# A change to a kernel

A Trainium2 kernel in raw Bass for eight cores. Each change is traced through the code before it is run; then its result is given, and at the end why.

## The inputs

From the reference program:

~~~python
D_MODEL = 1024
BATCH = 8
SEQ = 2048
DEPTH = 1
DEC_BATCH = 128
DEC_SEQ = 8
MIX_WIDTH = D_MODEL
GLA_WIDTH = MIX_WIDTH // 2
CONV_CH = MIX_WIDTH - GLA_WIDTH
GLA_HEADS = 4
GLA_DV = GLA_WIDTH // GLA_HEADS
GLA_DK = GLA_DV // 2
GLA_KW = GLA_HEADS * GLA_DK
GATE_RANK = 16
GATE_NORM = 16.0
GLA_CHUNK = 16
CONV_K = 3
D_FF = 4 * D_MODEL
N_MOD = 6
EPS = 1e-6
IN_SIZES = (GLA_KW, GLA_KW, GLA_WIDTH, GATE_RANK, GLA_WIDTH, CONV_CH, CONV_CH, CONV_CH)
D_IN_PROJ = 2 * GLA_KW + 2 * GLA_WIDTH + GATE_RANK + 3 * CONV_CH
def setup_inputs(seed: int = 0) -> dict:
    key = jax.random.key(seed)
    ks = jax.random.split(key, 24)
    nrm = lambda k, s, sc: jax.random.normal(k, s, jnp.float32) * sc
    return {
        "x_prompt": nrm(ks[0], (BATCH, SEQ, D_MODEL), 1.0),
        "x_sample": nrm(ks[1], (DEC_BATCH, DEC_SEQ, D_MODEL), 1.0),
        "state_gla": nrm(ks[2], (DEPTH, DEC_BATCH, GLA_HEADS, GLA_DK, GLA_DV), 0.3),
        "state_conv": nrm(ks[3], (DEPTH, DEC_BATCH, CONV_K - 1, CONV_CH), 1.0),
        "c_prompt": nrm(ks[4], (BATCH, D_MODEL), 1.0),
        "c_sample": nrm(ks[5], (DEC_BATCH, D_MODEL), 1.0),
        "w_ada": nrm(ks[6], (DEPTH, D_MODEL, N_MOD * D_MODEL), 0.5 * D_MODEL ** -0.5),
        "b_ada": nrm(ks[7], (DEPTH, N_MOD * D_MODEL), 0.02),
        "norm1_g": 1.0 + nrm(ks[8], (DEPTH, D_MODEL), 0.02),
        "w_in": nrm(ks[9], (DEPTH, D_MODEL, D_IN_PROJ), D_MODEL ** -0.5),
        "w_gate_up": nrm(ks[10], (DEPTH, GATE_RANK, GLA_KW), GATE_RANK ** -0.5),
        "b_gate": nrm(ks[11], (DEPTH, GLA_KW), 0.02),
        "gla_norm_g": 1.0 + nrm(ks[12], (DEPTH, GLA_WIDTH), 0.02),
        "w_conv": nrm(ks[13], (DEPTH, CONV_K, CONV_CH), CONV_K ** -0.5),
        "w_out": nrm(ks[14], (DEPTH, MIX_WIDTH, D_MODEL), MIX_WIDTH ** -0.5),
        "norm2_g": 1.0 + nrm(ks[15], (DEPTH, D_MODEL), 0.02),
        "w_up": nrm(ks[16], (DEPTH, D_MODEL, D_FF), D_MODEL ** -0.5),
        "w_down": nrm(ks[17], (DEPTH, D_FF, D_MODEL), D_FF ** -0.5),
        "final_g": 1.0 + nrm(ks[18], (D_MODEL,), 0.02),
    }
~~~

## The kernel

This version passes the check below. Parts that the changes do not touch are left out, as marked.

~~~python
from contextlib import ExitStack
import numpy as np
import ml_dtypes
import concourse.bass as bass
import concourse.mybir as mybir
from concourse.bass_utils import run_bass_kernel_spmd
F32 = mybir.dt.float32
BF16 = mybir.dt.bfloat16
AF = mybir.ActivationFunctionType
ALU = mybir.AluOpType
EPS = 1e-6
NCORES = 8
D = 1024
DIN = 3088
DFF = 4096
NE = 8
ESZ = DFF // NE
NT = 17
LAST = NT - 1
NX = 5
NB = 4
SPOS = 9
LAG = 3
NBLK = 9
NU = NBLK * NE
DT = NT + 4
VECS = (1, 0, 2, 4, 3, 5)
VEC_SLOT = {0: 0, 1: 1, 3: 2, 4: 3}
ADA_SLOT = (0, 1, 2, 0, 1, 2, 1, 2, 0, 1, 2, 0)
ADA_USE = [ADA_SLOT[:j + 1].count(ADA_SLOT[j]) for j in range(12)]
MOD_AT = {6: 6, 7: 7, 8: 9, 9: 8, 10: 10, 12: 11}
def V(apobj, dims):
    return bass.AP(apobj.tensor, apobj.offset, [list(apobj.ap[0])] + [list(d) for d in dims])
C_BG, C_WC, C_NG, C_GG, C_BA, C_EP, C_ES, C_SMT = 0, 2, 14, 30, 34, 82, 210, 338
NCF = 354
CB_ID, CB_MP, CB_MS, CB_SP, CB_SS = 0, 128, 256, 384, 640
NCB = 896
# ... lines 38 to 54 left out
def row_of(i):
    return i if i < SPOS else i - 1
def block_tiles(b):
    return [j for j in (2 * b, 2 * b + 1) if j < NT]
SEL_IN = {5: (10, 0), 6: (10, 1), 7: (11, 0), 8: (11, 1)}
def evac_after(u):
    d = u - LAG
    return d // NE if d >= 0 and d % NE == NE - 1 else None
def norms_in(u):
    b, e = u // NE, u % NE
    first, second = (2, 6) if b else (6, 7)
    if e in (first, second) and b + 1 < NBLK:
        j = 2 * (b + 1) + (e == second)
        if j < NT:
            return [NT + j]
    return []
def x_slot(n):
    return n if n < 7 else (n - 7) % NX
def x_use(n):
    return len([m for m in range(n + 1) if x_slot(m) == x_slot(n)])
def late_outs(k):
    return {5: (0, 1, None), 6: (2, 3, 4)}.get(k, (k - 2 if k > 6 else None, None, None))
def pe_order():
    yield "bT", 0
    yield "bT", 1
    yield "mod", 0
    yield "bT", 2
    yield "bT", 3
    for j in (1, 2, 3):
        yield "mod", j
    yield "bgz", 0
    yield "v", 0
    yield "bgu", 0
    yield "bgu", 1
    for j in (1, 2, 3):
        yield "v", j
    for m in range(4):
        yield "bqk", m
    yield "r", 0
    yield "r", 1
    yield "att", 0
    yield "r", 2
# ... lines 97 to 187 left out
            for n in norms_in(u):
                if n < DT:
                    yield "T", n
        if u in SEL_IN:
            yield "sel", SEL_IN[u]
        yield "down", u - LAG
def block_size(u):
    return 128 * len(block_tiles(u // NE))
def fills_of(u):
    return 4 * block_size(u) // 512
BANK = {"gz": 0, "gu": 0, "mod": 0, "v": 1, "oT": 1, "C": 2, "r": 3,
        "att": 4, "o": 4, "qk": 5, "kT": 5, "kv": 5, "B": 6, "T": 7, "H": 7}
UPS = (0, 1, 6, 7)
FIRST = (2, 3, 6, 7, 0)
def bank_uses():
    used, fills = {}, [0] * 8
    ring = [0]
    ring_first = [0]
    def use(key, bank):
        fills[bank] += 1
        used[key] = (bank, fills[bank])
    def next_up():
        ring[0] += 1
        return UPS[(ring[0] - 1) % 4]
    for what, i in pe_order():
        if what in ("bgz", "bgu", "bqk", "bH", "bC", "bB") or (what in ("v", "r") and i < NB) or (what == "mod" and i in (4, 5)):
            use((what, i), FIRST[ring_first[0] % 5])
            ring_first[0] += 1
        elif what == "mod" and i < 4:
            use(("mod", i), (0, 2, 3, 0)[i])
        elif what == "bT":
            if i == NB - 1:
                for q in range(4):
                    use(("bT", q), 4 + q)
        elif what == "T":
            bank = 7 if i != NT else 2
# ... lines 224 to 247 left out
def build_program():
    nc = bass.Bass("TRN2", target_bir_lowering=False)
    def din(name, shape, dt=F32):
        return nc.dram_tensor(name, list(shape), dt, kind="ExternalInput").ap()
    def dout(name, shape):
        return nc.dram_tensor(name, list(shape), F32, kind="ExternalOutput").ap()
# ... lines 254 to 258 left out
    w_ada = din("w_ada", [12, 128, 4096])
    b_row = din("b_ada_row", [1, 6 * D])
    w_vgd = din("w_in_vg", [128, 8 * 528])
# ... lines 262 to 275 left out
    x1d = nc.dram_tensor("x1_spill", [NT * 128, D], F32, kind="Internal").ap()
    U = bank_uses()
    with ExitStack() as es:
        E = es.enter_context
        def sb(name, shape, dt=F32):
            return E(nc.sbuf_tensor(name, list(shape), dt))
        def sem(name):
            return E(nc.semaphore(name))
        wmix = sb("wmix", [128, 4224 + 5 * 4096 + 8192], BF16)
        wpre = sb("wpre", [128, 6 * 4096], BF16)
        late = sb("late", [128, 4096])
        w_vg = wmix[:, 0:4224].rearrange("p (k n) -> p k n", k=8)
# ... lines 288 to 302 left out
        cst_f = sb("cst_f", [128, NCF])
# ... lines 304 to 307 left out
        modT = sb("modT", [128, 4, 8, 17])
        G = [sb("G_p", [128, D]), sb("G_s", [128, D])]
        modc = [sb(f"modc{i}", [18, 512]) for i in range(2)]
# ... lines 311 to 345 left out
        hTb = h2b.rearrange("p (k t) -> p k t", k=8)
# ... lines 347 to 360 left out
        def flat(t):
            return t[:, :, :].rearrange("p a b -> p (a b)")
        aT = [flat(hT[0]), flat(hT[1]), flat(za).bitcast(BF16), flat(zb).bitcast(BF16), flat(hin).bitcast(BF16)]
        pb = [E(nc.psum_tensor(f"pb{i}", [128, 512], F32)) for i in range(8)]
        pbb = [p[:, :].bitcast(BF16) for p in pb]
        ident_b = cst_b[:, CB_ID:CB_ID + 128]
        in_cst, in_cst2, in_cT, in_brow, in_us = sem("in_cst"), sem("in_cst2"), sem("in_cT"), sem("in_b_row"), sem("in_u_s")
        in_ada = [sem(f"in_ada{i}") for i in range(3)]
        in_vg, in_H, in_C, in_r, in_B, in_qk = [sem(f"in_w_{n}") for n in ("vg", "H", "C", "r", "B", "qk")]
        in_wo = sem("in_w_out")
        in_up = [sem(f"in_up{e}") for e in range(NE)]
        in_dn = [sem(f"in_dn{e}") for e in range(NE)]
        in_x = [sem(f"in_x{i}") for i in range(NX + 2)]
        in_xfirst = [sem(f"in_xfirst{i}") for i in range(NB + 1)]
        out_x = [sem(f"out_x{i}") for i in range(NX + 2)]
        in_sg, in_fg = sem("in_sg"), sem("in_fg")
        out_gs, out_cs, out_cp, out_gp = sem("out_glas"), sem("out_convs"), sem("out_convp"), sem("out_glap")
        full = [sem(f"bank_full{i}") for i in range(8)]
        free = [sem(f"bank_free{i}") for i in range(8)]
        cleared, nbg_neg, c_exp, c_sig, c_silu = [sem(n) for n in ("cleared", "nbg_neg", "c_exp", "c_sig", "c_silu")]
        modpost, qm_clear = sem("modpost"), sem("qm_clear")
# ... lines 382 to 388 left out
        qm_ready, qm_read, km_ready, sg_cast, sg_ready = [sem(n) for n in ("qm_ready", "qm_read", "km_ready", "sg_cast", "sg_ready")]
# ... lines 390 to 396 left out
        CONSTS_IN = 16 * 3
        def mod_bc(slot):
            return V(modT[:, slot, 0, 1:2], [[17, 8], [1, 16], [0, 8]])
        def by_seq(v):
            return v.rearrange("p (k s t) -> p k s t", k=8, s=16)
        def part(i):
            return slice(128 * i, 128 * (i + 1))
        def h_dst(n, kc):
            if n < NB:
                return hTb[:, kc, part(n)]
            if n < NT:
                return hT[n % 2][:, kc, :]
            j = n - NT
            return h2T[(j // 2) % 2][:, kc, (j % 2) * 128:(j % 2 + 1) * 128]
        def v_of(i):
            return v_b4[:, 512 * i:512 * (i + 1)] if i < NB else v_bf[i % 2]
        def sr_of(i):
            return f5[:, 512 * i:512 * (i + 1)] if i < NB else sr[i % 2]
        def er_of(i):
            return flat(hin) if i < NB and i % 2 else er[:, :]
        def mix_of(i, kc):
            return mixTb[:, kc, part(i)] if i < NB else mixT[i % 2][:, kc, :]
        def qin_of(i, hh):
            return qinb[hh][:, :, part(i)] if i < NB else qinz[hh]
        def kin_of(i):
            return kinb[:, :, part(i)] if i < NB else kin
        def eq_last(i, c):
            t = 512 * c + 128 * i + 127
            return eqb[:, t:t + 1] if i < NB else eq[i % 2][:, c, 127:128]
        def gates(i):
            return 1 if i < NB else i - NB + 2
        def qins(i):
            return 2 * (i - NB + 1)
        def conv_no(i):
            return i - NB + 1
        U_SHIFTS = LAST - NB + 1
        def h2_tile(j):
            return h2T[(j // 2) % 2][:, :, (j % 2) * 128:(j % 2 + 1) * 128]
        def transposed(n):
            return in_T[n % 2], 16 * len([m for m in range(DT, n + 1) if m % 2 == n % 2])
        def h2_count(j):
            return len([m for m in range(DT - NT, j + 1) if m != SPOS])
        RELU = {}
        FILLS = [(u, f) for u in range(NU) for f in range(fills_of(u))]
        for u, f in FILLS:
            RELU[u, f] = len(RELU) + 1
        def tensor_program(pe):
            def filled(key):
                pe.wait_ge(full[U[key][0]], U[key][1])
            def emptied(key):
                pe.wait_ge(free[U[key][0]], U[key][1])
            def take(key):
                b, n = U[key]
                if n > 1:
                    pe.wait_ge(free[b], n - 1)
                return b
            def group(b, out, lhsT, rhs, nk, signal=True):
                for kc in range(nk):
                    m = pe.matmul(out, lhsT=lhsT(kc), rhs=rhs(kc), start=(kc == 0), stop=(kc == nk - 1))
                if signal:
                    m.then_inc(full[b], 1)
            def by_feature(key, w, h):
                b = take(key)
                for j in range(4):
                    group(b, pb[b][:, j * 128:(j + 1) * 128], lambda kc: w[:, kc, j * 128:(j + 1) * 128],
                          lambda kc: h[:, kc, :], 8, j == 3)
            for what, i in pe_order():
                if what == "mod":
                    b = take(("mod", i))
                    pe.wait_ge(c_silu, 1)
                    a = ada[ADA_SLOT[i]]
                    pe.wait_ge(in_ada[ADA_SLOT[i]], 16 * ADA_USE[i])
                    if i // 2 in VEC_SLOT:
                        for h in range(4):
                            group(b, pb[b][:, h * 32:h * 32 + 17], lambda kc: a[:, kc, h * 128:(h + 1) * 128],
                                  lambda kc: scT[:, kc, :], 8, h == 3)
                    else:
                        group(b, pb[b][0:17, 0:512], lambda kc: scT[:, kc, :], lambda kc: a[:, kc, :], 8)
                elif what == "sel":
# ... lines 476 to 479 left out
                    esel = cst_f[0:18, C_EP:C_EP + 128] if g == 0 else cst_f[0:18, C_ES:C_ES + 128]
                    pe.matmul(pb[b][:, :], lhsT=esel, rhs=modc[j % 2][:, :], start=True, stop=True).then_inc(full[b], 1)
                elif what == "bT":
                    pe.wait_ge(in_cst, CONSTS_IN)
                    pe.wait_ge(xn_ready, i + 1)
                    for kc in range(8):
                        c0 = (kc % 2) * 512 + i * 128
                        t = pe.transpose(out=pbb[4 + kc // 2][:, c0:c0 + 128], in_=xn[i % 2][:, kc * 128:(kc + 1) * 128], identity=ident_b)
                        if i == NB - 1 and kc % 2:
                            t.then_inc(full[4 + kc // 2], 1)
                    if i < NB - 1:
                        t.then_inc(xn_read, 1)
                elif what == "T":
# ... lines 493 to 495 left out
                    for kc in range(8):
                        t = pe.transpose(out=pbb[b][:, kc * 128:(kc + 1) * 128], in_=xn[i % 2][:, kc * 128:(kc + 1) * 128],
                                         identity=ident_b)
                    t.then_inc(full[b], 1)
                elif what == "gz":
                    b = take(("gz", i))
                    pe.wait_ge(in_vg, 16)
                    if i == SPOS:
                        pe.wait_ge(mod_s, 1)
                    else:
                        emptied(("T", i))
                    group(b, pb[b][0:16, 0:128], lambda kc: w_vg[:, kc, 512:528], lambda kc: hT[i % 2][:, kc, :], 8)
                elif what == "bgz":
                    b = take((what, i))
                    pe.wait_ge(in_vg, 16)
                    for q in range(4):
                        emptied(("bT", q))
                    group(b, pb[b][0:16, :], lambda kc: w_vg[:, kc, 512:528], lambda kc: hTb[:, kc, :], 8)
                elif what == "bgu":
                    b = take((what, i))
                    emptied(("bgz", 0))
                    pe.wait_ge(in_cst, CONSTS_IN)
                    pe.matmul(pb[b][:, :], lhsT=wg_sb[0:16, i * 128:(i + 1) * 128], rhs=gzb, start=True, stop=True).then_inc(full[b], 1)
                elif what in ("bqk", "bH", "bC", "bB"):
                    w, arrived = {"bqk": (w_qk, in_qk), "bH": (w_H, in_H), "bC": (w_C, in_C), "bB": (w_B, in_B)}[what]
# ... lines 521 to 523 left out
                elif what == "H":
                    pe.wait_ge(in_H, 16)
                    by_feature(("H", i), w_H, hT[i % 2])
                elif what == "C":
                    pe.wait_ge(in_C, 16)
                    by_feature(("C", i), w_C, hT[i % 2])
                elif what == "B":
                    pe.wait_ge(in_B, 16)
                    by_feature(("B", i), w_B, hT[i % 2])
                elif what == "qk":
                    pe.wait_ge(in_qk, 16)
                    by_feature(("qk", i), w_qk, hT[i % 2])
                elif what == "gu":
                    b = take(("gu", i))
                    for c in range(2):
                        m = pe.matmul(pb[b][:, 128 + c * 128:256 + c * 128], lhsT=wg_sb[0:16, c * 128:(c + 1) * 128],
                                      rhs=gz_sb, start=True, stop=True)
                    m.then_inc(full[b], 1)
                elif what == "v":
                    b = take(("v", i))
                    group(b, pb[b][:, :], lambda kc: h_dst(i, kc), lambda kc: w_vg[:, kc, 0:512], 8)
                elif what == "r":
                    b = take(("r", i))
                    pe.wait_ge(in_r, 16)
                    group(b, pb[b][:, :], lambda kc: h_dst(i, kc), lambda kc: w_r[:, kc, :], 8)
                elif what == "att":
                    b = take(("kT", i))
                    emptied(("qk", i) if i >= NB else ("bqk", 3))
                    for c in range(2):
                        t = pe.transpose(out=pbb[b][:, c * 128:(c + 1) * 128], in_=kin_of(i)[:, c, :], identity=ident_b)
                    t.then_inc(full[b], 1)
                    b = take(("att", i))
                    if i < NB:
# ... lines 557 to 560 left out
                    for h in range(4):
                        m = pe.matmul(pb[b][:, h * 128:(h + 1) * 128], lhsT=kin_of(i)[:, h // 2, :], rhs=qin_of(i, h % 2)[:, h // 2, :],
                                      start=True, stop=True)
                    m.then_inc(full[b], 1)
                elif what == "o":
                    emptied(("v", i))
                    emptied(("att", i))
                    b = take(("o", i))
                    if i == SPOS:
                        pe.wait_ge(sg_cast, 4)
                    elif row_of(i) > 0:
                        pe.wait_ge(S_cast, row_of(i))
                    for h in range(4):
# ... lines 574 to 577 left out
                        else:
# ... lines 579 to 581 left out
                            if h < 3:
                                m.then_inc(qm_read, 1)
                    m.then_inc(full[b], 1)
                elif what == "kv":
                    emptied(("kT", i))
                    b = take(("kv", i))
                    for h in range(4):
                        c, hh = h // 2, h % 2
                        m = pe.matmul(pb[b][hh * 64:(hh + 1) * 64, c * 128:(c + 1) * 128], lhsT=kin_tok[:, h * 64:(h + 1) * 64],
                                      rhs=v_of(i)[:, h * 128:(h + 1) * 128], start=True, stop=True)
                    m.then_inc(full[b], 1)
                elif what == "kvs":
                    b = take((what, i))
# ... lines 595 to 615 left out
                elif what == "up":
                    b8, e = i // NE, i % NE
                    T = block_size(i)
# ... lines 619 to 635 left out
                elif what == "down":
                    b8, e = i // NE, i % NE
                    T = block_size(i)
# ... lines 639 to 647 left out
                    for u, t, half in parts:
# ... lines 649 to 655 left out
                        if e == NE - 1:
                            m.then_inc(full[b], 1)
        def act_order():
            yield "silu", 0
# ... lines 660 to 686 left out
            yield "oT", 1
            for k in range(NB, NT):
                if k > NB:
                    yield "oT", k - 2
                yield "gz", k
                yield "H", k
                if k == LAST:
                    yield "sq", NT + 1
                if k > NB:
                    yield "kT", k - 1
                yield "gu", k
                yield "v", k
                yield "eqek", k
# ... lines 700 to 712 left out
                    yield "sel", (5, 0)
                    yield "sel", (5, 1)
                yield "r", k
                if k == SPOS + 1:
                    for m in range(4, 8):
                        yield "km", m
                if k == SPOS - 1:
                    yield "sg_cast", 0
                if k + 2 <= NT:
                    yield "sq", k + 2
            yield "oT", LAST - 1
            yield "relu", 0
            yield "kT", LAST
            yield "relu", 1
# ... lines 727 to 741 left out
        def scalar_program(act):
            def filled(key):
                act.wait_ge(full[U[key][0]], U[key][1])
            def emptied(key):
                act.wait_ge(free[U[key][0]], U[key][1])
            fins = 0
            for what, i in act_order():
# ... lines 749 to 763 left out
                elif what == "sg_cast":
                    act.wait_ge(in_sg, 16)
                    for g in range(4):
                        act.activation(out=Ssbf[:, 4 * g:4 * g + 4, :, :], in_=sg[:, 4 * g:4 * g + 4, :, :], func=AF.Copy).then_inc(sg_cast, 1)
                elif what == "sq":
                    c = 3 * (i % 2)
# ... lines 770 to 784 left out
                    act.wait_ge(sq_done, i + 1)
                    act.activation(out=ss[:, c + 1:c + 2], in_=ss[:, c:c + 1], func=AF.Ln, scale=1.0 / D, bias=eps_ap).then_inc(ln_done, 1)
                    act.wait_ge(ln_done, i + 1)
                    act.activation(out=ss[:, c + 2:c + 3], in_=ss[:, c + 1:c + 2], func=AF.Exp, scale=-0.5).then_inc(rstd_ready, 1)
                elif what == "bT":
                    b = U["bT", i][0]
                    act.wait_ge(modpost, 2)
                    emptied(("mod", 2))
                    emptied(("mod", 3))
                    filled(("bT", i))
                    for kc in (2 * i, 2 * i + 1):
                        a = act.activation(out=hTb[:, kc, :], in_=pbb[b][:, (kc % 2) * 512:(kc % 2 + 1) * 512], func=AF.Identity,
                                           scale=modT[:, 0, kc, 0:1], bias=modT[:, 1, kc, 0:1])
                    a.then_inc(free[b], 1)
                elif what == "bgz":
# ... lines 800 to 817 left out
                elif what == "km":
# ... lines 819 to 824 left out
                    for q in (2 * i, 2 * i + 1):
                        act.activation(out=km[:, q % 8, :], in_=kin_tok, func=AF.Copy,
                                       scale=cst_f[:, C_SMT + q:C_SMT + q + 1]).then_inc(km_ready, 1)
                elif what == "bH":
                    filled((what, i))
# ... lines 830 to 935 left out
                elif what == "fin":
# ... lines 937 to 941 left out
                    else:
                        act.wait_ge(*transposed(last))
                    act.wait_ge(y_added, 2 * (i + 1))
                    if i >= 2:
# ... lines 946 to 951 left out
        def dve_order():
            yield "silu", 0
            yield "xn", 0
            yield "xn", 1
            yield "xn", 2
            yield "xn", 3
            for j in range(2):
                yield "modc", j
            yield "modpost", 0
            for j in (2, 3):
                yield "modc", j
            yield "bT", 0
            yield "bT", 2
            yield "xn", 4
            yield "bscan", 0
            for m in range(4):
                yield "bqk", m
            yield "r", 0
            yield "r", 1
# ... lines 971 to 986 left out
            for k in range(NB, NT):
# ... lines 988 to 1040 left out
                if end is not None:
                    yield "out", end
                if k == SPOS + 1:
                    yield "kve", 6
                    yield "kve", 7
                if k == 7:
                    yield "modpost", 1
            yield "qk", LAST
            yield "sqr", 0
            yield "out", LAST - 1
            yield "att", LAST
            yield "sqr", 1
            yield "S", LAST
# ... lines 1054 to 1072 left out
        def vector_program(dve):
            def filled(key):
                dve.wait_ge(full[U[key][0]], U[key][1])
            def emptied(key):
                dve.wait_ge(free[U[key][0]], U[key][1])
            tmp_read = [None, None]
            def take_tmp(half):
                if tmp_read[half]:
                    dve.wait_ge(*tmp_read[half])
            for what, i in dve_order():
                if what == "silu":
# ... lines 1084 to 1086 left out
                                      in1=ct_e.rearrange("p (k s) -> p k s", k=8), op=ALU.mult).then_inc(c_silu, 1)
                    dve.wait_ge(in_cst, CONSTS_IN)
                    dve.tensor_scalar(out=nbg[:, :], in0=cst_f[:, C_BG:C_BG + 2], scalar1=-1.0, scalar2=None, op0=ALU.mult).then_inc(nbg_neg, 1)
                elif what == "modc":
                    filled(("mod", i))
                    b = U["mod", i][0]
                    if i // 2 in VEC_SLOT:
                        dve.tensor_tensor(out=modT[:, VEC_SLOT[i // 2], 4 * (i % 2):4 * (i % 2) + 4, :],
                                          in0=pb[b][:, 0:128].rearrange("p (k s) -> p k s", k=4)[:, :, 0:17],
                                          in1=V(cst_f[:, C_BA + 4 * i:C_BA + 4 * i + 1], [[1, 4], [0, 17]]), op=ALU.add).then_inc(free[b], 1)
                    else:
                        if i >= 10:
                            filled(("sel", (i - 6, 1)))
                        dve.tensor_copy(out=modc[i % 2][0:17, :], in_=pb[b][0:17, 0:512]).then_inc(free[b], 1)
                elif what == "modpost":
                    slot, last = (0, 1) if i == 0 else (2, 7)
                    emptied(("mod", last - 1))
                    emptied(("mod", last))
                    dve.tensor_scalar(out=modT[:, slot, :, :], in0=modT[:, slot, :, :], scalar1=1.0, scalar2=None,
                                      op0=ALU.add).then_inc(modpost, 1)
                    dve.wait_ge(modpost, 2 * i + 1)
                    dve.tensor_tensor(out=modT[:, slot, :, :], in0=modT[:, slot, :, :], in1=V(cst_f[:, C_NG + 8 * i:C_NG + 8 * i + 1], [[1, 8], [0, 17]]),
                                      op=ALU.mult).then_inc(modpost, 1)
                elif what == "xn":
                    dve.wait_ge(rstd_ready, i + 1)
                    c = 3 * (i % 2) + 2
                    dve.tensor_scalar(out=xn[i % 2][:, :], in0=xr[x_slot(i)], scalar1=ss[:, c:c + 1], scalar2=None,
                                      op0=ALU.mult).then_inc(xn_ready, 1)
                elif what == "T" and i >= DT:
                    dve.wait_ge(modpost, 4)
                    for j in (8, 9):
                        emptied(("mod", j))
                    dve.wait_ge(*transposed(i))
                    if i == NT + SPOS:
                        for half in range(2):
                            take_tmp(half)
# ... lines 1123 to 1126 left out
                        for kc in range(8):
                            d = dve.tensor_scalar(out=h_dst(i, kc), in0=h_dst(i, kc), scalar1=modT[:, 2, kc, 0:1],
                                                  scalar2=modT[:, 3, kc, 0:1], op0=ALU.mult, op1=ALU.add)
                        d.then_inc(h2_ready, 1)
                elif what == "T":
                    b = U["T", i][0]
                    dve.wait_ge(modpost, 2 if i < NT else 4)
                    for j in (2, 3):
                        emptied(("mod", j if i < NT else 6 + j))
                    if i > NT + 3:
                        filled(("up", NE * ((i - NT) // 2 - 2) + NE - 1, 1))
                    filled(("T", i))
                    sc, sh = (0, 1) if i < NT else (2, 3)
# ... lines 1140 to 1145 left out
                        for kc in range(8):
                            d = dve.tensor_scalar(out=h_dst(i, kc), in0=pbb[b][:, kc * 128:(kc + 1) * 128], scalar1=modT[:, sc, kc, 0:1],
                                                  scalar2=modT[:, sh, kc, 0:1], op0=ALU.mult, op1=ALU.add)
                        d.then_inc(free[b], 1)
                elif what == "bT":
                    b = U["bT", i][0]
                    dve.wait_ge(modpost, 2)
                    emptied(("mod", 2))
                    emptied(("mod", 3))
                    filled(("bT", i))
                    for kc in (2 * i, 2 * i + 1):
                        d = dve.tensor_scalar(out=hTb[:, kc, :], in0=pbb[b][:, (kc % 2) * 512:(kc % 2 + 1) * 512], scalar1=modT[:, 0, kc, 0:1],
                                              scalar2=modT[:, 1, kc, 0:1], op0=ALU.mult, op1=ALU.add)
                    d.then_inc(free[b], 1)
                elif what == "bscan":
# ... lines 1161 to 1186 left out
                elif what == "bz":
                    dve.wait_ge(tap_c, i + 1)
                    dve.scalar_tensor_tensor(out=z_b4[:, i, 1:512], in0=u_b4[:, i, 0:511], scalar=wc[:, 1, i:i + 1], in1=z_b4[:, i, 1:512],
                                             op0=ALU.mult, op1=ALU.add).then_inc(tap_b, 1)
                    dve.wait_ge(tap_b, i + 1)
                    dve.scalar_tensor_tensor(out=z_b4[:, i, 2:512], in0=u_b4[:, i, 0:510], scalar=wc[:, 0, i:i + 1], in1=z_b4[:, i, 2:512],
                                             op0=ALU.mult, op1=ALU.add).then_inc(z_first, 1)
                elif what == "bB":
                    filled((what, i))
# ... lines 1196 to 1239 left out
                elif what == "scan":
# ... lines 1241 to 1244 left out
                    dve.tensor_tensor_scan(out=cum.rearrange("p c t -> p (c t)"), data0=cst_b[:, c0:c0 + 256],
                                           data1=el.rearrange("p c t -> p (c t)"), initial=0.0,
                                           op0=ALU.mult, op1=ALU.add).then_inc(cum_ready, 1)
                elif what == "qm":
                    dve.wait_ge(qin_ready, qins(SPOS))
# ... lines 1250 to 1256 left out
                elif what == "kve":
                    b = U["kvs", i][0]
                    filled(("kvs", i))
                    dve.tensor_tensor(out=sg[:, 2 * i:2 * i + 2, :, :], in0=pb[b][:, :].rearrange("p (s c v) -> p s c v", s=2, c=2),
                                      in1=sg[:, 2 * i:2 * i + 2, :, :], op=ALU.add).then_inc(free[b], 1)
                elif what == "S":
                    filled(("kv", i))
# ... lines 1264 to 1287 left out
                elif what == "sqr":
                    T = block_size(i)
# ... lines 1290 to 1295 left out
                elif what == "evac":
# ... lines 1297 to 1305 left out
                    if i == NBLK - 1:
                        emptied(("down", i, 0, 1))
                        x = xr[x_slot(NT + LAST)]
                        dve.tensor_tensor(out=x[:, 512:1024], in0=x[:, 512:1024], in1=tmpG[:, 512:1024], op=ALU.add).then_inc(y_last, 1)
                elif what == "fin" and i == LAST:
                    x = xr[x_slot(NT + i)]
# ... lines 1312 to 1322 left out
                                             op0=ALU.mult, op1=ALU.mult).then_inc(fin_done, 1)
        def pool_order():
            yield "ada", 0
            yield "x", 2
            yield "x", 3
            yield "ada", 1
            yield "ada", 2
            yield "clear", 0
            yield "w_in", 0
            yield "srr", 0
            yield "S", 0
            yield "Tm", 1
            yield "tap", 0
# ... lines 1336 to 1387 left out
        def gpsimd_program(pool):
            def filled(key):
                pool.wait_ge(full[U[key][0]], U[key][1])
            def emptied(key):
                pool.wait_ge(free[U[key][0]], U[key][1])
            def load_ada(j):
                if j == 8:
                    filled(("out", NB - 1, 1))
                elif j >= 3:
                    filled(("mod", max(m for m in range(j) if ADA_SLOT[m] == ADA_SLOT[j])))
                pool.dma_start(out=pre_chunk[ADA_SLOT[j]], in_=w_ada[j]).then_inc(in_ada[ADA_SLOT[j]], 16)
            for what, i in pool_order():
                if what == "clear":
# ... lines 1401 to 1414 left out
                elif what == "hist":
                    pool.tensor_copy(out=u_p[:, :, 0:2], in_=u_b4[:, :, 510:512]).then_inc(u_shift, 1)
                elif what == "ada":
                    load_ada(i)
                elif what == "x":
                    pool.dma_start(out=xr[i], in_=xp[i * 128:(i + 1) * 128, :]).then_inc(in_xfirst[i], 16)
                elif what == "w_in":
                    load_ada(3)
                    pool.dma_start(out=wmix[:, 0:4224], in_=w_vgd).then_inc(in_vg, 16)
                    pool.dma_start(out=xr[NB], in_=xp[NB * 128:(NB + 1) * 128, :]).then_inc(in_xfirst[NB], 16)
                    pool.dma_start(out=mix_chunk[4], in_=w_qkd).then_inc(in_qk, 16)
                    pool.dma_start(out=mix_chunk[2], in_=w_rd).then_inc(in_r, 16)
                    pool.dma_start(out=mix_chunk[0], in_=w_Hd).then_inc(in_H, 16)
                    pool.dma_start(out=mix_chunk[1], in_=w_Cd).then_inc(in_C, 16)
                    pool.dma_start(out=mix_chunk[3], in_=w_Bd).then_inc(in_B, 16)
                    load_ada(4)
                    load_ada(5)
                    for half in range(2):
                        pool.dma_start(out=mix_chunk[5 + half], in_=w_out[:, half * 4 * D:(half + 1) * 4 * D]).then_inc(in_wo, 16)
                elif what == "T":
# ... lines 1435 to 1440 left out
                    else:
                        t = SPOS % 2
                        dst = h2T[(SPOS // 2) % 2][:, :, t * 128:(t + 1) * 128].rearrange("p k (s t) -> p k s t", s=16)
                    pool.tensor_tensor(out=dst, in0=by_seq(tmpG[:, :]), in1=mod_bc(1 if i < NT else 3), op=ALU.add).then_inc(mod_s, 1)
                elif what == "u_state":
                    pool.wait_ge(in_us, 16)
                    pool.tensor_copy(out=u_s[:, :, :, 0:2], in_=u_s0.rearrange("p (c s j) -> p c s j", c=4, s=16)).then_inc(u_state, 1)
                elif what == "conv1" and i == SPOS:
# ... lines 1449 to 1457 left out
                    pool.wait_ge(z_b, conv_no(i))
                    pool.tensor_tensor(out=za[:, :, :], in0=za[:, :, :], in1=zb[:, :, :], op=ALU.add).then_inc(z_ab, 1)
                    pool.tensor_copy(out=u_s0.rearrange("p (c s j) -> p c s j", c=4, s=16), in_=u_s[:, :, :, 8:10]).then_inc(u_state, 1)
                elif what == "conv1":
# ... lines 1462 to 1469 left out
                    pool.wait_ge(z_b, conv_no(i))
                    pool.tensor_tensor(out=za[:, :, :], in0=za[:, :, :], in1=zb[:, :, :], op=ALU.add).then_inc(z_ab, 1)
                elif what == "conv2":
                    pool.wait_ge(z_ab, conv_no(i))
# ... lines 1474 to 1480 left out
                    pool.wait_ge(z_c, conv_no(i))
                    pool.tensor_tensor(out=za[:, :, :], in0=za[:, :, :], in1=zb[:, :, :], op=ALU.add).then_inc(z_ready, 1)
                    if i == LAST:
                        pool.tensor_copy(out=cv_p, in_=u_p[:, :, 128:130]).then_inc(u_shift, 1)
                    elif i != SPOS:
                        pool.tensor_copy(out=u_p[:, :, 0:2], in_=u_p[:, :, 128:130]).then_inc(u_shift, 1)
                elif what == "out":
                    x = xr[x_slot(i)]
                    for half in range(2):
                        emptied(("out", i, half))
                        pool.tensor_tensor(out=x[:, half * 512:(half + 1) * 512], in0=x[:, half * 512:(half + 1) * 512],
                                           in1=tmpG[:, half * 512:(half + 1) * 512], op=ALU.add).then_inc(x1_added, 1)
                elif what == "S":
                    emptied(("kv", i))
# ... lines 1495 to 1546 left out
        def sync_program(sp):
            def filled(key):
                sp.wait_ge(full[U[key][0]], U[key][1])
            def emptied(key):
                sp.wait_ge(free[U[key][0]], U[key][1])
# ... lines 1552 to 1564 left out
            def store_x1(j):
                sp.wait_ge(x1_added, 2 * (j + 1))
                sp.dma_start(out=x1d[j * 128:(j + 1) * 128, :], in_=xr[x_slot(j)]).then_inc(out_x[x_slot(j)], 16)
            def transpose(n):
                sp.wait_ge(xn_ready, n + 1)
                filled(("up", NE * ((n - NT) // 2 - 2) + NE - 1, 1))
                sp.dma_start_transpose(out=h2_tile(n - NT), in_=xn[n % 2][:, :]).then_inc(in_T[n % 2], 16)
            def load_brow(j):
                sp.dma_start(out=modc[j % 2][17:18, :], in_=b_row[:, j * 512:(j + 1) * 512]).then_inc(in_brow, 16)
# ... lines 1574 to 1580 left out
            sp.dma_start(out=cst_b[:, CB_MP:NCB], in_=cbd[:, CB_MP:NCB]).then_inc(in_cst2, 16)
            sp.dma_start(out=cst_f[:, C_EP:NCF], in_=cfd[:, C_EP:NCF]).then_inc(in_cst2, 16)
            load_brow(4)
            load_brow(5)
# ... lines 1585 to 1632 left out
            for s in range(NX + 2):
                last = s == x_slot(NT + LAST)
                sp.wait_ge(out_x[s], 16 * (len([n for n in range(2 * NT) if x_slot(n) == s]) + last))
            sp.wait_ge(out_cs, 16)
            sp.wait_ge(out_cp, 16)
# ... lines 1638 to 1645 left out
_CACHE = {}
def kernel(x_prompt, x_sample, state_gla, state_conv, c_prompt, c_sample, w_ada, b_ada, norm1_g, w_in,
# ... lines 1648 to 1656 left out
    chunk = lambda w: np.ascontiguousarray(w.reshape(-1, 128, w.shape[1]).transpose(1, 0, 2).reshape(128, -1))
    cols = lambda v: np.ascontiguousarray(v.reshape(-1, 128).T)
    wi, wa, wu, wd = f(w_in)[0], f(w_ada)[0], f(w_up)[0], f(w_down)[0]
    vecs = [cols(f(b_gate)[0])] + [cols(f(w_conv)[0][j]) for j in range(3)]
    vecs += [cols(f(norm1_g)[0]), cols(f(norm2_g)[0]), cols(f(gla_norm_g)[0])]
    ba = np.concatenate([f(b_ada)[0, v * D:(v + 1) * D] for v in VECS])
    vecs += [cols(ba)]
    shared = {
        "w_ada": np.stack([chunk(wa[:, v * D + h * 512:v * D + (h + 1) * 512]) for v in VECS for h in range(2)]),
        "b_ada_row": ba.reshape(1, -1),
        "w_in_vg": chunk(wi[:, 512:1040]), "w_in_H": chunk(wi[:, 2576:3088]), "w_in_C": chunk(wi[:, 2064:2576]),
        "w_in_r": chunk(wi[:, 1040:1552]), "w_in_B": chunk(wi[:, 1552:2064]), "w_in_qk": chunk(wi[:, 0:512]),
        "w_gate_up": f(w_gate_up)[0], "w_out": chunk(f(w_out)[0]),
        "w_up": np.stack([chunk(wu[:, e * ESZ:(e + 1) * ESZ]) for e in range(NE)]),
        "w_down": np.stack([chunk(wd[e * ESZ:(e + 1) * ESZ]) for e in range(NE)]),
# ... lines 1672 to 1699 left out
~~~

## The check

Each version is built for the chip and then run in the instruction-level simulator with its race detector on. The run must end, and the outputs must be finite and agree with the reference within bounds. A version can fail by a data race, a semaphore race, a deadlock, NaN or inf, wrong values, a read of memory that it has not written, or a refusal by the build. The simulator fills memory that was never written with NaN and refuses most reads of bytes that still belong to an earlier tile.

## Change 1, to the kernel above

~~~diff
--- before.py
+++ after.py
@@ -80,14 +80,15 @@
     yield "mod", 0
     yield "bT", 2
     yield "bT", 3
-    for j in (1, 2, 3):
-        yield "mod", j
-    yield "bgz", 0
-    yield "v", 0
+    yield "mod", 1
+    yield "vpart", 0
+    yield "mod", 2
+    yield "vpart", 1
+    yield "mod", 3
+    yield "vpart", 2
+    yield "vpart", 3
     yield "bgu", 0
     yield "bgu", 1
-    for j in (1, 2, 3):
-        yield "v", j
     for m in range(4):
         yield "bqk", m
     yield "r", 0
@@ -191,6 +192,9 @@
         if u in SEL_IN:
             yield "sel", SEL_IN[u]
         yield "down", u - LAG
+def vparts(q):
+    return {0: [(-1, (0,)), (0, (0,)), (1, (0,)), (2, (0,))],
+            1: [(-1, (1,)), (0, (1,)), (1, (1,)), (2, (1,)), (3, (0, 1))]}.get(q, [(j, (q,)) for j in range(-1, NB)])
 def block_size(u):
     return 128 * len(block_tiles(u // NE))
 def fills_of(u):
@@ -210,11 +214,17 @@
         ring[0] += 1
         return UPS[(ring[0] - 1) % 4]
     for what, i in pe_order():
-        if what in ("bgz", "bgu", "bqk", "bH", "bC", "bB") or (what in ("v", "r") and i < NB) or (what == "mod" and i in (4, 5)):
+        if what == "vpart":
+            for j, quarters in vparts(i):
+                if 0 in quarters:
+                    use(("bgz", 0) if j < 0 else ("v", j), (2, 3, 1, 4, 5)[j + 1])
+        elif what == "bgu":
+            use((what, i), 6 + i)
+        elif what in ("bqk", "bH", "bC", "bB") or (what == "r" and i < NB) or (what == "mod" and i in (4, 5)):
             use((what, i), FIRST[ring_first[0] % 5])
             ring_first[0] += 1
         elif what == "mod" and i < 4:
-            use(("mod", i), (0, 2, 3, 0)[i])
+            use(("mod", i), 0)
         elif what == "bT":
             if i == NB - 1:
                 for q in range(4):
@@ -466,7 +476,7 @@
                     pe.wait_ge(c_silu, 1)
                     a = ada[ADA_SLOT[i]]
                     pe.wait_ge(in_ada[ADA_SLOT[i]], 16 * ADA_USE[i])
-                    if i // 2 in VEC_SLOT:
+                    if i < 4 or i // 2 in VEC_SLOT:
                         for h in range(4):
                             group(b, pb[b][:, h * 32:h * 32 + 17], lambda kc: a[:, kc, h * 128:(h + 1) * 128],
                                   lambda kc: scT[:, kc, :], 8, h == 3)
@@ -499,18 +509,26 @@
                     t.then_inc(full[b], 1)
                 elif what == "gz":
                     b = take(("gz", i))
-                    pe.wait_ge(in_vg, 16)
+                    pe.wait_ge(in_vg, 32)
                     if i == SPOS:
                         pe.wait_ge(mod_s, 1)
                     else:
                         emptied(("T", i))
                     group(b, pb[b][0:16, 0:128], lambda kc: w_vg[:, kc, 512:528], lambda kc: hT[i % 2][:, kc, :], 8)
-                elif what == "bgz":
-                    b = take((what, i))
-                    pe.wait_ge(in_vg, 16)
-                    for q in range(4):
-                        emptied(("bT", q))
-                    group(b, pb[b][0:16, :], lambda kc: w_vg[:, kc, 512:528], lambda kc: hTb[:, kc, :], 8)
+                elif what == "vpart":
+                    pe.wait_ge(in_vg, 16 * (1 + i // 2))
+                    emptied(("bT", i))
+                    for j, quarters in vparts(i):
+                        key = ("bgz", 0) if j < 0 else ("v", j)
+                        b = take(key) if 0 in quarters else U[key][0]
+                        for q in quarters:
+                            for kc in (2 * q, 2 * q + 1):
+                                if j < 0:
+                                    m = pe.matmul(pb[b][0:16, :], lhsT=w_vg[:, kc, 512:528], rhs=hTb[:, kc, :], start=(kc == 0), stop=(kc == 7))
+                                else:
+                                    m = pe.matmul(pb[b][:, :], lhsT=h_dst(j, kc), rhs=w_vg[:, kc, 0:512], start=(kc == 0), stop=(kc == 7))
+                        if i == 3:
+                            m.then_inc(full[b], 1)
                 elif what == "bgu":
                     b = take((what, i))
                     emptied(("bgz", 0))
@@ -690,6 +708,8 @@
                     yield "oT", k - 2
                 yield "gz", k
                 yield "H", k
+                if k == SPOS:
+                    yield "sg_cast", 0
                 if k == LAST:
                     yield "sq", NT + 1
                 if k > NB:
@@ -716,8 +736,6 @@
                 if k == SPOS + 1:
                     for m in range(4, 8):
                         yield "km", m
-                if k == SPOS - 1:
-                    yield "sg_cast", 0
                 if k + 2 <= NT:
                     yield "sq", k + 2
             yield "oT", LAST - 1
@@ -788,9 +806,8 @@
                     act.activation(out=ss[:, c + 2:c + 3], in_=ss[:, c + 1:c + 2], func=AF.Exp, scale=-0.5).then_inc(rstd_ready, 1)
                 elif what == "bT":
                     b = U["bT", i][0]
-                    act.wait_ge(modpost, 2)
-                    emptied(("mod", 2))
-                    emptied(("mod", 3))
+                    act.wait_ge(modpost, 2 * i + 2)
+                    emptied(("mod", i))
                     filled(("bT", i))
                     for kc in (2 * i, 2 * i + 1):
                         a = act.activation(out=hTb[:, kc, :], in_=pbb[b][:, (kc % 2) * 512:(kc % 2 + 1) * 512], func=AF.Identity,
@@ -955,13 +972,11 @@
             yield "xn", 1
             yield "xn", 2
             yield "xn", 3
-            for j in range(2):
-                yield "modc", j
-            yield "modpost", 0
-            for j in (2, 3):
-                yield "modc", j
-            yield "bT", 0
-            yield "bT", 2
+            for q in range(4):
+                yield "modc", q
+                yield "modpost", q
+                if q % 2 == 0:
+                    yield "bT", q
             yield "xn", 4
             yield "bscan", 0
             for m in range(4):
@@ -1044,7 +1059,7 @@
                     yield "kve", 6
                     yield "kve", 7
                 if k == 7:
-                    yield "modpost", 1
+                    yield "modpost", 4
             yield "qk", LAST
             yield "sqr", 0
             yield "out", LAST - 1
@@ -1090,7 +1105,13 @@
                 elif what == "modc":
                     filled(("mod", i))
                     b = U["mod", i][0]
-                    if i // 2 in VEC_SLOT:
+                    if i < 4:
+                        for v in range(2):
+                            d = dve.tensor_tensor(out=modT[:, v, 2 * i:2 * i + 2, :],
+                                                  in0=pb[b][:, 64 * v:64 * v + 64].rearrange("p (k s) -> p k s", k=2)[:, :, 0:17],
+                                                  in1=V(cst_f[:, C_BA + 8 * v + 2 * i:C_BA + 8 * v + 2 * i + 1], [[1, 2], [0, 17]]), op=ALU.add)
+                        d.then_inc(free[b], 1)
+                    elif i // 2 in VEC_SLOT:
                         dve.tensor_tensor(out=modT[:, VEC_SLOT[i // 2], 4 * (i % 2):4 * (i % 2) + 4, :],
                                           in0=pb[b][:, 0:128].rearrange("p (k s) -> p k s", k=4)[:, :, 0:17],
                                           in1=V(cst_f[:, C_BA + 4 * i:C_BA + 4 * i + 1], [[1, 4], [0, 17]]), op=ALU.add).then_inc(free[b], 1)
@@ -1099,13 +1120,16 @@
                             filled(("sel", (i - 6, 1)))
                         dve.tensor_copy(out=modc[i % 2][0:17, :], in_=pb[b][0:17, 0:512]).then_inc(free[b], 1)
                 elif what == "modpost":
-                    slot, last = (0, 1) if i == 0 else (2, 7)
-                    emptied(("mod", last - 1))
+                    slot, kcs, last = (0, slice(2 * i, 2 * i + 2), i) if i < 4 else (2, slice(0, 8), 7)
+                    n = kcs.stop - kcs.start
+                    c0 = C_NG + slot * 4 + kcs.start
                     emptied(("mod", last))
-                    dve.tensor_scalar(out=modT[:, slot, :, :], in0=modT[:, slot, :, :], scalar1=1.0, scalar2=None,
+                    if i == 4:
+                        emptied(("mod", last - 1))
+                    dve.tensor_scalar(out=modT[:, slot, kcs, :], in0=modT[:, slot, kcs, :], scalar1=1.0, scalar2=None,
                                       op0=ALU.add).then_inc(modpost, 1)
                     dve.wait_ge(modpost, 2 * i + 1)
-                    dve.tensor_tensor(out=modT[:, slot, :, :], in0=modT[:, slot, :, :], in1=V(cst_f[:, C_NG + 8 * i:C_NG + 8 * i + 1], [[1, 8], [0, 17]]),
+                    dve.tensor_tensor(out=modT[:, slot, kcs, :], in0=modT[:, slot, kcs, :], in1=V(cst_f[:, c0:c0 + 1], [[1, n], [0, 17]]),
                                       op=ALU.mult).then_inc(modpost, 1)
                 elif what == "xn":
                     dve.wait_ge(rstd_ready, i + 1)
@@ -1113,7 +1137,7 @@
                     dve.tensor_scalar(out=xn[i % 2][:, :], in0=xr[x_slot(i)], scalar1=ss[:, c:c + 1], scalar2=None,
                                       op0=ALU.mult).then_inc(xn_ready, 1)
                 elif what == "T" and i >= DT:
-                    dve.wait_ge(modpost, 4)
+                    dve.wait_ge(modpost, 10)
                     for j in (8, 9):
                         emptied(("mod", j))
                     dve.wait_ge(*transposed(i))
@@ -1130,7 +1154,7 @@
                         d.then_inc(h2_ready, 1)
                 elif what == "T":
                     b = U["T", i][0]
-                    dve.wait_ge(modpost, 2 if i < NT else 4)
+                    dve.wait_ge(modpost, 8 if i < NT else 10)
                     for j in (2, 3):
                         emptied(("mod", j if i < NT else 6 + j))
                     if i > NT + 3:
@@ -1149,9 +1173,8 @@
                         d.then_inc(free[b], 1)
                 elif what == "bT":
                     b = U["bT", i][0]
-                    dve.wait_ge(modpost, 2)
-                    emptied(("mod", 2))
-                    emptied(("mod", 3))
+                    dve.wait_ge(modpost, 2 * i + 2)
+                    emptied(("mod", i))
                     filled(("bT", i))
                     for kc in (2 * i, 2 * i + 1):
                         d = dve.tensor_scalar(out=hTb[:, kc, :], in0=pbb[b][:, (kc % 2) * 512:(kc % 2 + 1) * 512], scalar1=modT[:, 0, kc, 0:1],
@@ -1326,6 +1349,7 @@
             yield "x", 2
             yield "x", 3
             yield "ada", 1
+            yield "vg", 0
             yield "ada", 2
             yield "clear", 0
             yield "w_in", 0
@@ -1418,9 +1442,11 @@
                     load_ada(i)
                 elif what == "x":
                     pool.dma_start(out=xr[i], in_=xp[i * 128:(i + 1) * 128, :]).then_inc(in_xfirst[i], 16)
+                elif what == "vg":
+                    pool.dma_start(out=wmix[:, 0:2112], in_=w_vgd[:, 0:2112]).then_inc(in_vg, 16)
                 elif what == "w_in":
+                    pool.dma_start(out=wmix[:, 2112:4224], in_=w_vgd[:, 2112:4224]).then_inc(in_vg, 16)
                     load_ada(3)
-                    pool.dma_start(out=wmix[:, 0:4224], in_=w_vgd).then_inc(in_vg, 16)
                     pool.dma_start(out=xr[NB], in_=xp[NB * 128:(NB + 1) * 128, :]).then_inc(in_xfirst[NB], 16)
                     pool.dma_start(out=mix_chunk[4], in_=w_qkd).then_inc(in_qk, 16)
                     pool.dma_start(out=mix_chunk[2], in_=w_rd).then_inc(in_r, 16)
@@ -1661,8 +1687,10 @@
     vecs += [cols(f(norm1_g)[0]), cols(f(norm2_g)[0]), cols(f(gla_norm_g)[0])]
     ba = np.concatenate([f(b_ada)[0, v * D:(v + 1) * D] for v in VECS])
     vecs += [cols(ba)]
+    parts = [np.concatenate([wa[:, v * D + 256 * q:v * D + 256 * (q + 1)] for v in VECS[:2]], axis=1) for q in range(4)]
+    parts += [wa[:, v * D + h * 512:v * D + (h + 1) * 512] for v in VECS[2:] for h in range(2)]
     shared = {
-        "w_ada": np.stack([chunk(wa[:, v * D + h * 512:v * D + (h + 1) * 512]) for v in VECS for h in range(2)]),
+        "w_ada": np.stack([chunk(w) for w in parts]),
         "b_ada_row": ba.reshape(1, -1),
         "w_in_vg": chunk(wi[:, 512:1040]), "w_in_H": chunk(wi[:, 2576:3088]), "w_in_C": chunk(wi[:, 2064:2576]),
         "w_in_r": chunk(wi[:, 1040:1552]), "w_in_B": chunk(wi[:, 1552:2064]), "w_in_qk": chunk(wi[:, 0:512]),
~~~

### Trace

**Step 1. Hunks in order.**
- `pe_order`: `bgz 0` and `v 0..3` become `vpart 0..3`, interleaved with `mod 1..3`.
- `vparts(q)`: lists (group, quarters); -1 stands for `bgz`.
- `bank_uses`: `bgz` and `v 0..3` go to banks 2, 3, 1, 4, 5; `bgu` to 6, 7; `mod 0..3` all to bank 0; the FIRST ring now starts at `bqk 0`.
- PE `mod`: `i < 4` takes the feature layout.
- PE `gz`: waits `in_vg` 32. PE `vpart`: waits `in_vg` at `16 * (1 + i // 2)`.
- ACT: `sg_cast` moves from the end of trip SPOS-1 to after `H` in trip SPOS; `bT` waits per quarter.
- DVE: `modc`, `modpost`, `bT` go by quarter; `modpost 1` becomes `modpost 4`; thresholds 2 and 4 become 8 and 10.
- Pool: the load of `wmix[:, 0:4224]` is split in two on `in_vg`.
- Host: `w_ada` parts 0..3 each hold 256 columns of two vectors.

**Step 2. Host layout against `modc`.**
Part q is 256 columns of `VECS[0]`, then 256 of `VECS[1]`. PE group h writes `pb[b][:, h*32 : h*32+17]`, so h = 0, 1 belong to vector 0 and h = 2, 3 to vector 1. `modc` reads `pb[b][:, 64*v : 64*v+64]` as k=2, s=32 and cuts 0:17, so only written columns are used. For q=3, v=1 the bias starts at `C_BA + 14` for two columns and the target is `modT[:, 1, 6:8, :]`. These agree.

**Step 3. `modpost` counts.**
Trips 0..3 end at 2, 4, 6, 8, and trip 4 at 10. The middle waits `2*i+1` are 1, 3, 5, 7, 9. For i=3, c0 = C_NG + 6 with n=2; for i=4, slot 2 gives c0 = C_NG + 8 with n=8. `bT q` waits `2*q+2` and `emptied(("mod", q))`. The latter is raised by the second of two DVE instructions, the one for the shifts, and `modpost` waits for it before touching the scales. ScalarE and VectorE queues are strict FIFO by the Trainium skill's PSUM page, so the first write precedes that increment. The values are right.

**Step 4. Accumulation in banks.**
Is a quarter's group damaged by another group in its bank? `bgz` owns bank 2, `v 0` bank 3, `v 1` bank 1, `v 2` bank 4, `v 3` bank 5. `start=(kc == 0)` fires once per bank. Between quarters only `mod` runs, in bank 0. For q=0 the groups are -1, 0, 1, 2; q=1 continues them and gives group 3 quarters 0 and 1; q=2 and q=3 serve all five. Every group meets kc 0..7 once, and stops at kc 7.

`v 2` needs bank 4: `take` waits the bank's earlier release, that of `bT 0`, and `vpart 0` has already waited for it. `v 3` opens in `vpart 1`, after `bT 1` frees bank 5. The fills rise only at `i == 3`, one increment each, so `filled` counts hold. No overlap appears.

**Step 5. Can the new order deadlock?**
`mod 1` takes bank 0 after DVE `modc 0`; then `bT 0` needs `full[4]`, which PE raised in `bT 3`, issued before `mod 1`. `vpart 0` needs DVE `bT 0`. `vpart 1` needs ACT `bT 1`, which needs `modpost` 4, after `modc 1`, which needs `mod 1`, issued earlier. The same holds for quarters 2 and 3.

On Pool, `load_ada(3)` waits for `full` of `mod 0`, and that needs only ada 0. The second half of `w_vg` is now issued before that wait, so it cannot be held by it. `bgu` takes banks 6 and 7 after `bT 2` and `bT 3`. `bqk 0..3` need the releases of `bgz`, `v 0`, `bgu 0` and `bgu 1`; `r 0` needs that of `mod 3`. The ACT evacuation order of these groups is left out, so it is not judged; no printed line closes a cycle.

**Step 6. The moved `sg_cast`.**
Could `kve` change `sg` before the cast reads it? `kve` waits `filled(("kvs", i))`, whose matmuls are left out; `km` reads `kin_tok`, and `kT` of SPOS is issued on ACT in trip SPOS+1. The cast is in trip SPOS, earlier on the same strict FIFO queue. PE `o` at SPOS waits `sg_cast` 4. Nothing printed contradicts the move.

**Step 7. `in_vg`, the split load.**
The lines are:
- `pool.dma_start(out=wmix[:, 0:2112], in_=w_vgd[:, 0:2112]).then_inc(in_vg, 16)` under `vg`;
- `pool.dma_start(out=wmix[:, 2112:4224], ...).then_inc(in_vg, 16)` at the head of `w_in`.

2112 = 4 * 528, so the first half is kc 0..3, which are exactly quarters 0 and 1. The byte split matches `vparts`.

PE waits 16 in `vpart 0` and `vpart 1`, and 32 in `vpart 2` and `vpart 3`. Is the value 16 reachable only by the first DMA? Pool's order is `ada 1`, `vg 0`, `ada 2`, `clear 0`, `w_in 0`. `load_ada(2)` has j=2, so neither branch of `load_ada` waits. `clear` is partly left out. The second load precedes `load_ada(3)`, so not even the wait on `mod 0` stands between. Nothing printed waits on `in_vg` or on a PE event before the second issue.

Thus both DMAs can be in flight on one semaphore. The Trainium skill's DMA page states that each of 16 engines posts its own +1, that completion is not FIFO, and that with two DMAs in flight on one semaphore a wait for the first's total can pass through the second's early increments. For example, 12 increments from the first and 4 from the second make 16 while shares of kc 0..3 have not landed. `vpart 0` then reads stale or unwritten `w_vg`.

**Step 8. Does another wait order it?**
`vpart 0` also waits `emptied(("bT", 0))`, which follows x, constants and ada 0; none of those is the first half of `w_vg`. `mod 1` waits `in_ada` of slot 1, a different DMA on different semaphores. So in `vpart 0` the threshold 16 is the only guard, and the second increment is unordered with it. The threshold 32 is sound, since it is the full total.

The former code raised `in_vg` once and waited for 16, the total. `in_cst` is waited only at its full `16 * 3`. `in_ada` is reused, but `load_ada(j)` for j >= 3 waits for a later `full` of the slot's last user. The new wait has no such protection.

**Step 9. Weighing.**
Layouts, banks, counts and order come out consistent in the printed lines. The intermediate wait on `in_vg`, with two unordered 16-increments, is a wait that different increments can meet, and this is a property of the program on every schedule. A data race on `wmix` is its consequence and comes second. The forecast is a semaphore race on `in_vg`; the remaining doubt is whether `clear` holds an unseen ordering wait.

Verdict before the run: it fails with a semaphore race (chance of passing: 10 in 100).

### Result

The version failed with a semaphore race.

~~~text
SemaphoreRace: PE (I-155) waits for semaphore $108 in_w_vg >= 16, which can be met by Pool (I-11034) (incremented it to 16) and also by Pool (I-11043) (incremented it to 32): on hardware the wait may pass after either.
~~~

## Trying a fix

Step 7 found this fault. `in_w_vg` ($108) is `in_vg`; the PE wait for 16 is the one in `vpart`; the Pool increments to 16 and 32 are the two half loads. A repair must order the second load's increment after the first's.

~~~diff
--- before.py
+++ after.py
@@ -1446,4 +1446,5 @@
                     pool.dma_start(out=wmix[:, 0:2112], in_=w_vgd[:, 0:2112]).then_inc(in_vg, 16)
                 elif what == "w_in":
+                    pool.wait_ge(in_vg, 16)
                     pool.dma_start(out=wmix[:, 2112:4224], in_=w_vgd[:, 2112:4224]).then_inc(in_vg, 16)
                     load_ada(3)
~~~

Pool now issues the second half only after all 16 counts of the first, so 16 has one meaning for PE and 32 stays the total. The wait needs only a DMA already issued, so it closes no cycle, and no semaphore is added. The remaining risk is a second fault in left-out lines, such as evacuation order or the moved `sg_cast`, which the first message may have hidden. Chance of passing: 80 in 100.

The patched version passed the check.

The run confirms that the added wait clears the race in the simulator's check; the patched version was not run on a chip. The wait cures the fault but adds more order than needed: the halves no longer overlap, and Pool's later instructions wait for the first. "A repair must order the second load's increment after the first's" is too strong: a semaphore per half, each waited at 16, needs no such order.

## Why change 1 failed

A wait for a DMA's full count is safe from an increment that it did not count only where that increment is ordered after the wait or after the increments that it counted. The Trainium skill's DMA page adds one semaphore per in-flight slot. Before the change one load raised `in_vg`, and PE waited for its full 16. A chip could be harmed too: PE could read kc 0..3 before they land (not run).

The trace in hindsight. The forecast was right, by the right cause: step 7 decided it and step 8 found no other guard. The statements of step 4 on the releases of banks 4 and 5, and on `mod` in bank 0, hold. Step 5 says too little where it states that `full` of `mod 0` needs only ada 0: `mod 0` also waits for `c_silu`, and PE's queue holds `bT 0` and `bT 1` before it. The verdict does not turn on this. Steps 5 and 6 left ACT's evacuation order and the `kvs` matmuls unjudged, and step 7 left `clear`. The failing result settles the doubt on `clear`, since no wait there orders the loads. The patched version, which keeps the bank, `modpost` and `sg_cast` lines, settles the others for the simulator's check.

To carry over. When one DMA load is split into two on the same semaphore and a wait for the first part's total is added, check that something orders the second DMA's increments after that wait or after the first DMA's completion; otherwise give each part its own semaphore, or wait for the total of both.
